# A change to a kernel

A Trainium2 kernel in Tile. Each change is traced through the code before it is run; then its result is given, and at the end why.

## The inputs

From the reference program:

~~~python
D_MODEL = 1024
BATCH = 1
SEQ = 1024
DEPTH = 1
D_MIX = D_MODEL
HEAD_DIM = 64
ATTN_WIDTH = D_MIX // 2
CONV_WIDTH = D_MIX - ATTN_WIDTH
N_HEADS = ATTN_WIDTH // HEAD_DIM
N_KV_HEADS = 2
GQA_GROUP = N_HEADS // N_KV_HEADS
KV_WIDTH = N_KV_HEADS * HEAD_DIM
N_CONV_GROUPS = CONV_WIDTH // HEAD_DIM
WINDOW = 128
CONV_K = 3
IN_WIDTH = ATTN_WIDTH + 2 * KV_WIDTH + 3 * CONV_WIDTH
N_KEYS = 128
N_EXPERTS = N_KEYS * N_KEYS
PEER_HEADS = 8
PEER_TOPK = 16
D_KEY = 256
D_HALF = D_KEY // 2
PEER_CHUNK = 128
EPS = 1e-6
NEG = -1e30
kernel_name = "hybrid_swa_sink_shortconv_peer_adaln"
_drawn_inputs = setup_inputs
def setup_inputs(seed: int = 0) -> dict:
    key = jax.random.key(seed)
    ks = jax.random.split(key, 20)
    D = D_MODEL
    f32 = jnp.float32
    return {
        "x": jax.random.normal(ks[0], (BATCH, SEQ, D), f32),
        "c": jax.random.normal(ks[1], (BATCH, D), f32),
        "w_ada": jax.random.normal(ks[2], (D, 6 * D), f32) * D ** -0.5,
        "b_ada": jax.random.normal(ks[3], (6 * D,), f32) * 0.02,
        "norm1_g": 1.0 + 0.02 * jax.random.normal(ks[4], (D,), f32),
        "w_in": jax.random.normal(ks[5], (D, IN_WIDTH), f32) * D ** -0.5,
        "b_in": jax.random.normal(ks[6], (IN_WIDTH,), f32) * 0.02,
        "attn_sinks": jax.random.normal(ks[7], (N_HEADS,), f32) * 0.5,
        "conv_w": jax.random.normal(ks[8], (CONV_K, CONV_WIDTH), f32) * CONV_K ** -0.5,
        "attn_out_g": 1.0 + 0.02 * jax.random.normal(ks[9], (ATTN_WIDTH,), f32),
        "conv_out_g": 1.0 + 0.02 * jax.random.normal(ks[10], (CONV_WIDTH,), f32),
        "w_out": jax.random.normal(ks[11], (D_MIX, D), f32) * D_MIX ** -0.5,
        "b_out": jax.random.normal(ks[12], (D,), f32) * 0.02,
        "norm2_g": 1.0 + 0.02 * jax.random.normal(ks[13], (D,), f32),
        "w_query": jax.random.normal(ks[14], (D, PEER_HEADS * D_KEY), f32) * D ** -0.5,
        "peer_keys1": jax.random.normal(ks[15], (PEER_HEADS, N_KEYS, D_HALF), f32) * D_HALF ** -0.5,
        "peer_keys2": jax.random.normal(ks[16], (PEER_HEADS, N_KEYS, D_HALF), f32) * D_HALF ** -0.5,
        "peer_u": jax.random.normal(ks[17], (N_EXPERTS, D), f32) * D ** -0.5,
        "peer_v": jax.random.normal(ks[18], (N_EXPERTS, D), f32) * PEER_HEADS ** -0.5,
        "final_g": 1.0 + 0.02 * jax.random.normal(ks[19], (D,), f32),
    }
def setup_inputs(seed=0):
    import zlib
    import numpy as np
    out = dict(_drawn_inputs(seed))
    spreads = {}
    factors = {'norm1_g': 2.99,
     'b_in': 2.671,
     'attn_sinks': 173.701,
     'attn_out_g': 14.636,
     'conv_out_g': 14.258,
     'b_out': 10.459,
     'norm2_g': 10.682,
     'final_g': 21.519}
    for name, (base, spread) in spreads.items():
        noise = np.random.default_rng([zlib.crc32(name.encode()), seed]).standard_normal(out[name].shape)
        drawn = base * np.exp(spread * noise) if base else spread * noise
        out[name] = __import__('jax').numpy.asarray(drawn.astype(out[name].dtype))
    for name, factor in factors.items():
        out[name] = (out[name] * factor).astype(out[name].dtype)
    return out
~~~

## The kernel

This version passes the check below. Parts that the changes do not touch are left out, as marked.

~~~python
from contextlib import ExitStack
import concourse.bass as bass
import concourse.tile as tile
from concourse import mybir
from concourse.masks import make_identity
from concourse._compat import with_exitstack
F32 = mybir.dt.float32
F32R = mybir.dt.float32r
BF16 = mybir.dt.bfloat16
I32 = mybir.dt.int32
U32 = mybir.dt.uint32
AF = mybir.ActivationFunctionType
ALU = mybir.AluOpType
PSUM = bass.MemoryType.PSUM
P = 128
T = 1024
D = 1024
NT = T // P
NC = D // P
NK = 128
# ... lines 21 to 36 stand in the diff
V_N2 = 74
V_MG = 82
V_CW = 90
V_C = 102
# ... lines 41 to 54 stand in the diff
    tc: tile.TileContext,
    x: bass.AP,
    vecs: bass.AP,
    w_ada: bass.AP,
    b_ada: bass.AP,
    w_in: bass.AP,
# ... lines 61 to 70 left out
):
    nc = tc.nc
    cst = ctx.enter_context(tc.tile_pool(name="cst", bufs=1))
    dr = ctx.enter_context(tc.tile_pool(name="dr", bufs=1, space=bass.MemoryType.DRAM))
# ... lines 75 to 92 left out
    hDH = cst.tile([P, NC, WD], F32R, name="hDH")
    hDL = cst.tile([P, NC, WD], F32R, name="hDL")
    x1_d = [dr.tile([P, D], F32, name=f"x1d{i}") for i in range(NT)]
    h2_d = {i: dr.tile([P, D], F32, name=f"h2d{i}") for i in SPARSE}
    a2_d = dr.tile([1, D], F32, name="a2_d")
    g2_d = dr.tile([1, D], F32, name="g2_d")
    s2_d = dr.tile([1, D], F32, name="s2_d")
    G_d = dr.tile([NTG, P, NK * TG], F32, name="G_d")
    idx = {}
    gates = {}
    def rms_rstd(srcs, dst, junk_pool, name):
        n = len(srcs)
        ss = cst.tile([P, n], F32, tag="ss", name=f"ss_{name}", bufs=2)
        for i, s in enumerate(srcs):
            junk = junk_pool.tile([P, D], BF16, tag="junk", name=f"junk_{name}{i}")
            nc.scalar.activation(junk, s, AF.Square, accum_out=ss[:, i : i + 1])
        rt = cst.tile([P, n], F32, tag="rt", name=f"rt_{name}", bufs=2)
        nc.scalar.activation(rt, ss, AF.Sqrt, scale=1.0 / D, bias=eps)
        nc.vector.reciprocal(dst, rt)
    def top16(vals, v, ix):
        nc.vector.max(v[:, 0:8], vals)
        nc.vector.max_index(ix[:, 0:8], v[:, 0:8], vals)
# ... lines 115 to 128 stand in the diff
        nc.gpsimd.memset(mask, 0.0)
        nc.gpsimd.affine_select(
            mask[:, :P], mask[:, :P], pattern=[[1, P]], compare_op=ALU.is_gt, fill=NEG, base=0, channel_multiplier=-1
        )
        nc.gpsimd.affine_select(
            mask[:, P:], mask[:, P:], pattern=[[-1, P]], compare_op=ALU.is_ge, fill=NEG, base=0, channel_multiplier=1
        )
        sel = fs.tile([P, 8, 16], F32, name="sel")
        nc.gpsimd.memset(sel, 0.0)
        for i in range(8):
            nc.gpsimd.memset(sel[0:64, i, 2 * i : 2 * i + 1], 1.0)
# ... lines 140 to 146 stand in the diff
        nc.gpsimd.iota(
            iotaA, pattern=[[1, 16], [0, 64]], base=0, channel_multiplier=0, allow_small_or_imprecise_dtypes=True
        )
        class Weights:
            def __init__(self, key):
                self.src = [(w_in, k) for k in range(18)] + [(w_out, k) for k in range(NC)]
                self.src += [(w_query, k) for k in range(16)]
                self.key, self.at, self.ready = key, 0, []
# ... lines 155 to 160 left out
                raw = fs.tile([P, NC, P], F32, tag="wraw", name=f"raw_{name}", bufs=2)
                nc.sync.dma_start(raw.rearrange("p c j -> p (c j)"), dram[k])
                H = fs.tile([P, NC, P], F32R, tag="wH", name=f"H_{name}", bufs=2)
# ... lines 164 to 173 left out
        class Front:
            def __init__(self, tiles, chunks, hH, hL, pool, key):
                self.tiles, self.hH, self.hL, self.fp, self.key = tiles, hH, hL, pool, key
                self.n = len(tiles)
# ... lines 178 to 183 stand in the diff
                return self.fp.tile([P, 512], F32, tag="s", name=name, bufs=4)
            def big(self, name):
                return self.fp.tile([P, 8 * self.W], F32, tag="big", name=name, bufs=2)
            def lin(self, name):
# ... lines 188 to 194 stand in the diff
                            nc.tensor.matmul(
                                ps[:, :w], wt[:, c, :], h[:, c, o : o + w], start=(k == 0), stop=(k == 3 * NC - 1)
                            )
                            k += 1
                    res.append((slice(o, o + w), ps[:, :w], a, n))
# ... lines 200 to 203 left out
            def norm_T(self, xb, rstd, A, sh, name):
                for i in range(self.n):
                    nc.vector.tensor_scalar(xb[:, i, :], xb[:, i, :], rstd[:, i : i + 1], None, op0=ALU.mult)
# ... lines 207 to 213 stand in the diff
                            )
                        nc.scalar.activation(
                            hf[:, o : o + w], pt[:, :w], AF.Identity, scale=A[:, c : c + 1], bias=sh[:, c : c + 1]
# ... lines 217 to 223 left out
            def att_scores(self, j, qo):
# ... lines 225 to 229 left out
                def small(tag):
                    return cst.tile([P, 8], F32, tag=tag, name=f"{tag}{i}", bufs=2)
                mx = small("mx")
# ... lines 233 to 239 stand in the diff
                                ps[:, jj * 256 : jj * 256 + wd],
                                qo[pr, 2 * m2 + jj, q0 : q0 + P],
# ... lines 242 to 274 left out
                for m2, kv, s in S:
                    for jj in range(2):
                        h = 4 * kv + 2 * m2 + jj
                        nc.vector.tensor_scalar(s[:, jj, lo:], s[:, jj, lo:], ri[:, h : h + 1], None, op0=ALU.mult)
# ... lines 279 to 289 stand in the diff
                                    m = 2 * m2 + jj
                                    nc.tensor.transpose(
                                        pt[:, m * P : (m + 1) * P], s[:, jj, half * P : (half + 1) * P], ident
                                    )
                        pT = self.fp.tile([P, 512], F32, tag="pT", name=f"pTs{i}_{kv}{half}", bufs=2)
# ... lines 295 to 303 left out
            def run(self, extra=None, dense=True, modulate1=None):
                key, fp, W, n = self.key, self.fp, self.W, self.n
                t0 = self.tiles[0]
                xb = self.load_x("xa")
                rstd1 = cst.tile([P, n], F32, tag="rstd1", name=f"rstd1_{key}")
                rms_rstd([xb[:, i, :] for i in range(n)], rstd1, fp, f"n1_{key}")
# ... lines 310 to 316 stand in the diff
                    bias = vec[:, V_BIN + blk : V_BIN + blk + 1]
# ... lines 318 to 324 stand in the diff
                        elif blk == B_K:
                            o = t0 * P + sl.start
# ... lines 327 to 333 stand in the diff
                                )
# ... lines 335 to 341 stand in the diff
                    for kind in range(3):
                        blk = 6 + 3 * cb + kind
                        if kind != 2:
                            if nxt < n and pend is None:
# ... lines 346 to 352 stand in the diff
                            for sl, ps, a, nn in res:
                                nc.scalar.activation(cc[:, sl], ps, AF.Identity, bias=bias)
                        elif kind == 1:
                            z = self.tmp(f"z{key}_{cb}")
# ... lines 357 to 369 left out
                        else:
                            for sl, ps, a, nn in res:
                                nc.vector.scalar_tensor_tensor(
                                    mixr[:, 4 + cb, sl], ps, bias, cv[:, sl], op0=ALU.add, op1=ALU.mult
                                )
                        if pend is not None:
                            self.att_out(pend[0], qo, pend[1])
# ... lines 377 to 387 stand in the diff
                    for (o, w, a, _), ps in zip(self.chunks, pss):
                        nc.tensor.matmul(ps[:16, :w], sel[:, m, :], sq[:, o : o + w], start=(m == 0), stop=(m == 7))
                for (o, w, a, _), ps in zip(self.chunks, pss):
                    nc.scalar.activation(hr[:, o : o + w], ps[:16, :w], AF.Sqrt, scale=1.0 / 64, bias=eps[:16, :])
                    nc.vector.reciprocal(hr[:, o : o + w], hr[:, o : o + w])
# ... lines 393 to 399 stand in the diff
                            mixr[:, m, o : o + w],
                            vec[:, V_MG + m : V_MG + m + 1],
                            pb[:, :w],
                            op0=ALU.mult,
# ... lines 404 to 420 stand in the diff
                            )
                        xs = x1[:, a : a + nn, m * P : (m + 1) * P]
# ... lines 423 to 429 stand in the diff
                    nc.sync.dma_start(x1_d[i], x1[:, j, :])
                self.norm_T(x1, rstd2, A2, acol[:, 24:32], "b")
                if not dense:
                    bc = self.big(f"bc{key}")
                    nc.sync.dma_start(bc[:, 0:D], a2_d[0].partition_broadcast(P))
                    nc.sync.dma_start(bc[:, D : 2 * D], s2_d[0].partition_broadcast(P))
                    for j, i in enumerate(self.tiles):
# ... lines 437 to 443 stand in the diff
                    nc.sync.dma_start(ky, keysT[hs])
# ... lines 445 to 454 stand in the diff
                                qq[:, (a + i) * P : (a + i + 1) * P],
                                ky,
# ... lines 457 to 461 left out
                    for j, i in enumerate(self.tiles):
                        if hs == 0:
                            tb[i] = sl_.tile([P, 2, 16, 8], BF16, tag="tb", name=f"tb{i}", bufs=ND)
                        if s == 0:
                            tvs[j] = sl_.tile([P, 2, 16], F32, tag=f"tv{j}", name=f"tv{i}_{h}", bufs=2)
                        ti = sl_.tile([P, 16], U32, tag="ti", name=f"ti{i}_{hs}", bufs=4)
                        top16(S[:, j * P : (j + 1) * P], tvs[j][:, s, :], ti)
# ... lines 469 to 475 stand in the diff
                scv[i] = sl_.tile([P, 8, 16], F32, tag="scv", name=f"scv{i}", bufs=ND)
                ci[i] = sl_.tile([P, 8, 16], U32, tag="ci", name=f"ci{i}", bufs=ND)
            cand = sl_.tile([P, 80], F32, tag="cand", name=f"cand{i}_{h}", bufs=2)
            v1, v2 = tv[:, 0, :], tv[:, 1, :]
            nc.vector.tensor_scalar(cand[:, 0:16], v2, v1[:, 0:1], None, op0=ALU.add)
            nc.vector.tensor_tensor(
# ... lines 482 to 484 left out
                op=ALU.add,
            )
            nc.vector.tensor_scalar(cand[:, 72:80], v1[:, 8:16], v2[:, 0:1], None, op0=ALU.add)
            top16(cand, scv[i][:, h, :], ci[i][:, h, :])
        def select(i):
            sc_ = scv[i]
            gt = cst.tile([P, P], F32, tag="gates", name=f"gates{i}", bufs=len(SPARSE))
            g3 = gt.rearrange("p (k h) -> p h k", h=8)
            nc.vector.tensor_tensor(g3, sc_, sc_[:, :, 0:1].to_broadcast([P, 8, 16]), op=ALU.subtract)
            nc.scalar.activation(gt, gt, AF.Exp)
            gsu = sl_.tile([P, 8], F32, tag="gs", name=f"gs{i}")
            nc.vector.tensor_reduce(gsu, g3, axis=mybir.AxisListType.X, op=ALU.add)
            nc.vector.reciprocal(gsu, gsu)
            gk = gt.rearrange("p (k h) -> p k h", h=8)
            nc.vector.tensor_tensor(gk, gk, gsu.unsqueeze(1).to_broadcast([P, 16, 8]), op=ALU.mult)
# ... lines 500 to 502 left out
            t0 = sl_.tile([P, P], U32, tag="t0", name=f"t0_{i}")
# ... lines 504 to 518 left out
            for s, cc in ((0, ca), (1, cb)):
                e = sl_.tile([P, P], F32, tag=f"e{s}", name=f"e{i}{s}", bufs=2)
                for q in range(2):
                    sl = slice(64 * q, 64 * q + 64)
# ... lines 523 to 530 left out
                    for m in (8, 4, 2):
                        nc.vector.tensor_tensor(eq[:, 0:m, :], eq[:, 0:m, :], eq[:, m : 2 * m, :], op=ALU.add)
                    nc.vector.tensor_tensor(e[:, sl], eq[:, 0, :], eq[:, 1, :], op=ALU.add)
                ef.append(e)
            return ef
# ... lines 536 to 542 stand in the diff
                    if kk == 0:
                        nc.vector.tensor_scalar(acc, w[:, 0, :], sc[:, 0:1], None, op0=ALU.mult)
                    else:
                        nc.vector.scalar_tensor_tensor(
                            acc, w[:, k, :], sc[:, kk : kk + 1], acc, op0=ALU.mult, op1=ALU.add
# ... lines 548 to 561 stand in the diff
        def modulate1(fp):
            for n in range(4):
                ada_col(n, ada_acc(fp, n))
            nc.vector.scalar_tensor_tensor(
                A1, acol[:, 8:16], 1.0, vec[:, V_N1 : V_N1 + NC], op0=ALU.add, op1=ALU.mult
            )
        def ada_rest(fp, n):
            acc = ada_acc(fp, n)
            hs = slice((n % 2) * 512, (n % 2) * 512 + 512)
            if n < 10:
                ada_col(n, acc)
            if n == 5:
                nc.vector.tensor_mul(gb, acol[:, 16:24], vec[:, V_BO : V_BO + NC])
            elif n in (6, 7):
                r = fp.tile([P, 512], F32, tag="adar", name=f"adar{n}")
                ada_row(fp, n, acc, r)
                nc.sync.dma_start(s2_d[:, hs], r[0:1, :])
            elif n in (8, 9):
                r = fp.tile([P, 512], F32, tag="adar", name=f"adar{n}")
                ada_row(fp, n, acc, r)
                n2 = fp.tile([P, 512], F32, tag="adaacc", name=f"n2_{n}", bufs=2)
                nc.sync.dma_start(n2, norm2_g[hs].partition_broadcast(P))
                nc.vector.scalar_tensor_tensor(r, r, 1.0, n2, op0=ALU.add, op1=ALU.mult)
                nc.sync.dma_start(a2_d[:, hs], r[0:1, :])
                if n == 9:
                    nc.vector.scalar_tensor_tensor(
                        A2, acol[:, 32:40], 1.0, vec[:, V_N2 : V_N2 + NC], op0=ALU.add, op1=ALU.mult
                    )
            elif n >= 10:
# ... lines 591 to 600 stand in the diff
            gT = gg.tile([P, P], F32, tag="gT", name=f"gT{i}", bufs=2)
            nc.scalar.copy(eT.rearrange("p a b -> p (a b)"), pt[:, : 2 * P])
            nc.scalar.copy(gT, pt[:, 2 * P : 3 * P])
            tg0 = DENSE.index(i) * (P // TG)
            for tg in range(P // TG):
                stg = gg.tile([P, NK, TG], F32, tag="stg", name=f"stg{i}_{tg}")
                for q in range(TG // 4):
                    t0 = tg * TG + q * 4
                    oh2 = gg.tile([P, 4, NK], F32, tag="oh2", name=f"oh2_{i}_{t0}", bufs=2)
                    nc.vector.tensor_tensor(
                        oh2,
                        iota4.rearrange("p e t -> p t e"),
                        eT[:, 1, t0 : t0 + 4].unsqueeze(2).to_broadcast([P, 4, NK]),
                        op=ALU.is_equal,
                    )
                    oh1 = gg.tile([P, NK, 4], BF16, tag="oh1", name=f"oh1_{i}_{t0}", bufs=2)
                    nc.vector.tensor_tensor(
                        oh1, iota4, eT[:, 0, t0 : t0 + 4].unsqueeze(1).to_broadcast([P, NK, 4]), op=ALU.is_equal
                    )
                    og = gg.tile([P, 4, NK], F32, tag="og", name=f"og_{i}_{t0}", bufs=2)
                    nc.gpsimd.tensor_tensor(
                        og,
                        oh1.rearrange("p e t -> p t e"),
# ... lines 624 to 630 stand in the diff
                        )
                    nc.scalar.copy(
                        stg[:, :, q * 4 : q * 4 + 4].rearrange("p e t -> p t e"),
                        ps.rearrange("p (t e) -> p t e", t=4),
# ... lines 635 to 731 stand in the diff
        Gt = {}
        def load_G(k):
            g = dp.tile([P, NTG, CB * TG], F32, tag="G", name=f"Gb{k}", bufs=2)
            nc.sync.dma_start(
                g, G_d.rearrange("g p f -> p g f")[:, :, k * CB * TG : (k + 1) * CB * TG]
# ... lines 737 to 746 left out
        def load_V(b, hf):
            L = dp.tile([P, 512], F32R, tag="VL", name=f"VL{b}_{hf}", bufs=2 * CB)
            raw = dp.tile([P, 512], F32, tag="V", name=f"V{b}_{hf}", bufs=2)
            nc.sync.dma_start(raw, peer_v[b * P : (b + 1) * P, hf * 512 : hf * 512 + 512])
            H = dp.tile([P, 512], F32R, tag="VH", name=f"VH{b}_{hf}", bufs=2 * CB)
# ... lines 752 to 758 stand in the diff
                sl = slice(a * P, (a + n) * P)
                ps = ps_d.tile([P, 512], F32, tag="a", name=f"A{b}_{a}")
                k = 0
                for u, h in ((UH, hDH), (UH, hDL), (UL, hDH)):
                    for c in range(NC):
                        nc.tensor.matmul(
# ... lines 765 to 770 stand in the diff
                w3 = w.rearrange("p (g t) -> p g t", t=TG)
                nc.vector.tensor_tensor(w3, w3, g, op=ALU.mult)
                H = dp.tile([P, WD], F32R, tag="WH", name=f"WH{b}", bufs=CB + 1)
                nc.scalar.copy(H, w)
                L = dp.tile([P, WD], F32R, tag="WL", name=f"WL{b}", bufs=CB + 1)
                nc.vector.tensor_tensor(L, w, H.bitcast(F32), op=ALU.subtract)
                Wp[b] = (H, L)
            return post
        def V(k, hf, t):
            hs = slice(hf * 512, hf * 512 + 512)
            ts_ = slice(t * P, (t + 1) * P)
            ps = ps_v.tile([P, 512], F32, tag="v", name=f"V{k}_{hf}_{t}")
            n = 0
            for b in range(k * CB, (k + 1) * CB):
                WH, WL = Wp[b]
                VH, VL = Vp[b, hf]
                for w, v in ((WH, VH), (WH, VL), (WL, VH)):
                    nc.tensor.matmul(ps, w[:, ts_], v, start=(n == 0), stop=(n == 3 * CB - 1))
# ... lines 789 to 797 stand in the diff
        for k in range(nk):
            if k + 1 < nk:
                seq.append(("A", (k + 1) * CB))
            seq += [("V", k, hf, t) for hf in range(2) for t in range(ND)]
# ... lines 802 to 806 left out
        post = None
        for u in seq:
            if u[0] == "A":
                b = u[1]
                if b + 1 < NK:
# ... lines 812 to 818 stand in the diff
                    post()
                    post = None
                nxt, cost, nload = V(k, hf, t), 2.6, 1
            yield cost * 0.5
            if post is not None:
                post()
            post = nxt
            for _ in range(nload):
                if todo:
                    load_V(*todo.pop(0))
            if u[0] == "V" and t == ND - 1 and k + 1 < nk:
# ... lines 830 to 838 stand in the diff
    def cols(v):
        return v.reshape(-1, P).T
# ... lines 841 to 844 left out
        for base in (1280, 1792, 768):
# ... lines 846 to 851 left out
    vecs = np.concatenate(
# ... lines 853 to 862 left out
        axis=1,
# ... lines 864 to 899 left out
~~~

## The check

Each version is built for the chip and then run in the instruction-level simulator with its race detector on. The run must end, and the outputs must be finite and agree with the reference within bounds. A version can fail by a data race, a semaphore race, a deadlock, NaN or inf, wrong values, a read of memory that it has not written, or a refusal by the build. The simulator fills memory that was never written with NaN and refuses most reads of bytes that still belong to an earlier tile. Tile gives a tile its slot at its first write; tiles of one tag take their slots in the order in which the code first writes them, while other ready work may be reordered; a deadlock over slots is found when the kernel is built.

## Change 1, to the kernel above

~~~diff
--- before.py
+++ after.py
@@ -21,16 +21,18 @@
 EPS = 1e-6
 NEG = -1e30
 LOW = -3.0e38
-DENSE = [0, 1, 2, 3, 4]
+SPARSE = [0, 1, 2]
+DENSE = [3, 4, 5, 6, 7]
 DENSE_CH = [(0, 3), (3, 2)]
-SPARSE = [5, 6, 7]
-SPARSE_CH = [(0, 3)]
 ND = len(DENSE)
 WD = ND * P
 TG = 32
 NTG = WD // TG
 CB = 4
-SPREAD = 1.03
+SPREAD = 0.96
+RATE_F = 0.4
+RATE_G = 0.6
+ORDERED = {mybir.EngineType.PE, mybir.EngineType.DVE, mybir.EngineType.Activation, mybir.EngineType.Pool}
 V_BADA = 0
 V_BIN = 48
 V_N1 = 66
@@ -41,14 +43,19 @@
 V_BO = 110
 V_NCOL = 118
 B_K = 4
-def merge(*streams):
-    live = [[0.0, float(total), gen] for gen, total in streams]
-    while live:
-        s = min(live, key=lambda e: e[0] / e[1])
-        try:
-            s[0] += next(s[2])
-        except StopIteration:
-            live.remove(s)
+class Beside:
+    def __init__(self, gen):
+        self.gen, self.due, self.done = gen, 0.0, 0
+    def run(self, cost, rate):
+        self.due += cost * rate
+        while self.due >= 1.0 and self.gen is not None:
+            self.due -= 1.0
+            self.done += 1
+            if next(self.gen, None) is None:
+                self.gen = None
+    def rest(self):
+        while self.gen is not None:
+            self.run(1.0, 1.0)
 @with_exitstack
 def block_kernel(
     ctx: ExitStack,
@@ -115,14 +122,16 @@
         nc.vector.match_replace(vals, v[:, 0:8], vals, LOW)
         nc.vector.max(v[:, 8:16], vals)
         nc.vector.max_index(ix[:, 8:16], v[:, 8:16], vals)
+    gp = ctx.enter_context(tc.tile_pool(name="gp", bufs=6))
+    gs = ctx.enter_context(tc.tile_pool(name="gs", bufs=1))
     with ExitStack() as fctx:
         sl_ = fctx.enter_context(tc.tile_pool(name="sl", bufs=1))
-        fs_ctx = fctx.enter_context(ExitStack())
-        fs = fs_ctx.enter_context(tc.tile_pool(name="fs", bufs=1))
-        ps_a = fctx.enter_context(tc.tile_pool(name="ps_a", bufs=4, space=PSUM))
-        ps_t = fctx.enter_context(tc.tile_pool(name="ps_t", bufs=4, space=PSUM))
-        def bank(pool, name):
-            return pool.tile([P, 512], F32, tag="b", name=name)
+        fs = fctx.enter_context(tc.tile_pool(name="fs", bufs=1))
+        pctx = ExitStack()
+        ps_a = pctx.enter_context(tc.tile_pool(name="ps_a", bufs=4, space=PSUM))
+        ps_t = pctx.enter_context(tc.tile_pool(name="ps_t", bufs=4, space=PSUM))
+        def bank(which, name):
+            return (ps_a if which == "a" else ps_t).tile([P, 512], F32, tag="b", name=name)
         kT = fs.tile([P, T], F32, name="kT")
         vt = fs.tile([P, NT, P], F32, name="vt")
         mask = fs.tile([P, 2 * P], F32, name="mask")
@@ -140,7 +149,7 @@
             nc.gpsimd.memset(sel[64:128, i, 2 * i + 1 : 2 * i + 2], 1.0)
         selT = fs.tile([16, 8, P], F32, name="selT")
         for i in range(8):
-            pt = bank(ps_t, f"selT_ps{i}")
+            pt = bank("t", f"selT_ps{i}")
             nc.tensor.transpose(pt[:16, :P], sel[:, i, :], ident)
             nc.vector.tensor_copy(selT[:, i, :], pt[:16, :P])
         iotaA = sl_.tile([P, 16, 64], BF16, name="iotaA")
@@ -178,6 +187,7 @@
                 self.W = self.n * P
                 self.chunks = [(a * P, n * P, a, n) for a, n in chunks]
                 self.weights = Weights(key)
+                self.cost = sum(24 * (w / 2350.0 + 0.014) for _, w, _, _ in self.chunks)
             def tmp(self, name):
                 return self.fp.tile([P, self.W + 2], F32, tag="t", name=name, bufs=5)
             def sq(self, name):
@@ -188,7 +198,7 @@
                 H, L = self.weights.take()
                 res = []
                 for o, w, a, n in self.chunks:
-                    ps = bank(ps_a, f"lin_{self.key}{name}_{a}")
+                    ps = bank("a", f"lin_{self.key}{name}_{a}")
                     k = 0
                     for wt, h in ((H, self.hH), (H, self.hL), (L, self.hH)):
                         for c in range(NC):
@@ -207,7 +217,7 @@
                 for c in range(NC):
                     hf = self.tmp(f"hf_{self.key}{name}_{c}")[:, : self.W]
                     for o, w, a, n in self.chunks:
-                        pt = bank(ps_t, f"nT_{self.key}{name}_{c}_{a}")
+                        pt = bank("t", f"nT_{self.key}{name}_{c}_{a}")
                         for i in range(n):
                             nc.tensor.transpose(
                                 pt[:, i * P : (i + 1) * P], xb[:, a + i, c * P : (c + 1) * P], ident
@@ -233,7 +243,7 @@
                 S = []
                 for m2 in range(2):
                     for kv in range(2):
-                        ps = bank(ps_t, f"S{i}_{m2}{kv}")
+                        ps = bank("t", f"S{i}_{m2}{kv}")
                         pr = slice(64 * kv, 64 * kv + 64)
                         for jj in range(2):
                             nc.tensor.matmul(
@@ -279,11 +289,11 @@
                 return S
             def att_out(self, j, qo, S):
                 i = self.tiles[j]
-                po = bank(ps_a, f"po{i}")
+                po = bank("a", f"po{i}")
                 halves = (0, 1) if i > 0 else (1,)
                 for kv in range(2):
                     for half in halves:
-                        pt = bank(ps_t, f"pT{i}_{kv}{half}")
+                        pt = bank("t", f"pT{i}_{kv}{half}")
                         for m2, kv_, s in S:
                             if kv_ == kv:
                                 for jj in range(2):
@@ -310,7 +320,7 @@
                 if modulate1 is not None:
                     modulate1()
                 self.norm_T(xb, rstd1, A1, acol[:, 0:8], "a")
-                yield 1.0
+                yield 3.0
                 mixr = self.big(f"mixr{key}").rearrange("p (m t) -> p m t", m=8)
                 qo = mixr[:, 0:4, :]
                 for blk in range(6):
@@ -318,7 +328,7 @@
                     if blk == B_K + 1:
                         vT = self.tmp(f"vT{key}")
                     res = self.lin(f"in{blk}")
-                    yield 0.9
+                    yield 0.9 * self.cost
                     for sl, ps, a, nn in res:
                         if blk < 4:
                             nc.scalar.activation(mixr[:, blk, sl], ps, AF.Identity, bias=bias)
@@ -327,7 +337,7 @@
                             nc.scalar.activation(kT[:, o : o + nn * P], ps, AF.Identity, bias=bias)
                         else:
                             nc.scalar.activation(vT[:, sl], ps, AF.Identity, bias=bias)
-                            pt = bank(ps_t, f"vt{key}{a}")
+                            pt = bank("t", f"vt{key}{a}")
                             for i in range(nn):
                                 nc.tensor.transpose(
                                     pt[:, i * P : (i + 1) * P], vT[:, (a + i) * P : (a + i + 1) * P], ident
@@ -335,7 +345,7 @@
                             nc.scalar.copy(
                                 vt[:, t0 + a : t0 + a + nn, :].rearrange("p a b -> p (a b)"), pt[:, : nn * P]
                             )
-                    yield 0.1
+                    yield 0.1 * self.cost
                 pend = None
                 nxt = 0
                 for cb in range(4):
@@ -346,7 +356,7 @@
                                 pend = (nxt, self.att_scores(nxt, qo))
                                 nxt += 1
                         res = self.lin(f"in{blk}")
-                        yield 0.9
+                        yield 0.9 * self.cost
                         bias = vec[:, V_BIN + blk : V_BIN + blk + 1]
                         if kind == 0:
                             cc = self.tmp(f"cc{key}_{cb}")
@@ -377,11 +387,11 @@
                             pend = None
                         if extra:
                             extra.pop(0)()
-                        yield 0.1
+                        yield 0.1 * self.cost
                 while extra:
                     extra.pop(0)()
                 hr = fp.tile([16, W], F32, tag="hr", name=f"hr{key}")
-                pss = [bank(ps_a, f"hss{key}{a}") for _, _, a, _ in self.chunks]
+                pss = [bank("a", f"hss{key}{a}") for _, _, a, _ in self.chunks]
                 for m in range(8):
                     sq = self.tmp(f"sq{key}_{m}")[:, :W]
                     nc.scalar.activation(sq, mixr[:, m, :], AF.Square)
@@ -393,7 +403,7 @@
                 for m in range(8):
                     hf = self.tmp(f"mf{key}_{m}")[:, :W]
                     for o, w, a, _ in self.chunks:
-                        pb = bank(ps_t, f"hb{key}_{m}_{a}")
+                        pb = bank("t", f"hb{key}_{m}_{a}")
                         nc.tensor.matmul(pb[:, :w], selT[:, m, :], hr[:, o : o + w], start=True, stop=True)
                         nc.vector.scalar_tensor_tensor(
                             hf[:, o : o + w],
@@ -404,17 +414,17 @@
                             op1=ALU.mult,
                         )
                     self.put(m, hf)
-                yield 1.0
+                yield 3.0
                 x1 = self.load_x("x1")
                 for m in range(NC):
                     o = self.tmp(f"os{key}_{m}")
                     res = self.lin(f"o{m}")
-                    yield 0.9
+                    yield 0.9 * self.cost
                     for sl, ps, a, nn in res:
                         nc.scalar.activation(
                             o[:, sl], ps, AF.Identity, scale=acol[:, 16 + m : 17 + m], bias=gb[:, m : m + 1]
                         )
-                        pt = bank(ps_t, f"oT{key}_{m}_{a}")
+                        pt = bank("t", f"oT{key}_{m}_{a}")
                         for i in range(nn):
                             nc.tensor.transpose(
                                 pt[:, i * P : (i + 1) * P], o[:, (a + i) * P : (a + i + 1) * P], ident
@@ -423,7 +433,7 @@
                         nc.vector.tensor_tensor(
                             xs, xs, pt[:, : nn * P].rearrange("p (a b) -> p a b", b=P), op=ALU.add
                         )
-                    yield 0.1
+                    yield 0.1 * self.cost
                 rstd2 = cst.tile([P, n], F32, tag="rstd2", name=f"rstd2_{key}")
                 rms_rstd([x1[:, i, :] for i in range(n)], rstd2, fp, f"n2_{key}")
                 for j, i in enumerate(self.tiles):
@@ -437,7 +447,7 @@
                         nc.vector.tensor_tensor(x1[:, j, :], x1[:, j, :], bc[:, 0:D], op=ALU.mult)
                         nc.vector.tensor_tensor(x1[:, j, :], x1[:, j, :], bc[:, D : 2 * D], op=ALU.add)
                         nc.sync.dma_start(h2_d[i], x1[:, j, :])
-                yield 1.0
+                yield 3.0
                 tvs = {}
                 for hs in range(16):
                     ky = fs.tile([P, P], F32, tag="key", name=f"key{key}_{hs}", bufs=3)
@@ -445,10 +455,10 @@
                     qq = self.tmp(f"qqs{key}_{hs}")
                     S = self.tmp(f"Sk{key}_{hs}")
                     res = self.lin(f"q{hs}")
-                    yield 0.9
+                    yield 0.9 * self.cost
                     for sl, ps, a, nn in res:
                         nc.scalar.copy(qq[:, sl], ps)
-                        pk = bank(ps_t, f"pk{key}_{hs}_{a}")
+                        pk = bank("t", f"pk{key}_{hs}_{a}")
                         for i in range(nn):
                             nc.tensor.matmul(
                                 pk[:, i * P : (i + 1) * P],
@@ -469,7 +479,7 @@
                         nc.gpsimd.tensor_copy(tb[i][:, s, :, h], ti)
                         if s == 1:
                             pairs_head(i, h, tvs[j])
-                    yield 0.1
+                    yield 0.1 * self.cost
         scv, ci, tb = {}, {}, {}
         def pairs_head(i, h, tv):
             if h == 0:
@@ -536,7 +546,7 @@
         def ada_acc(fp, n):
             acc = fp.tile([P, 512], F32, tag="adaacc", name=f"adaacc{n}", bufs=2)
             for q in range(4):
-                w = fp.tile([P, 2, 512], F32, tag="wada", name=f"wada{n}_{q}", bufs=4)
+                w = gp.tile([P, D], F32, tag="row", name=f"wada{n}_{q}").rearrange("p (k f) -> p k f", k=2)
                 nc.sync.dma_start(w, w_ada[n, :, 2 * q : 2 * q + 2, :])
                 for k in range(2):
                     kk = 2 * q + k
@@ -548,14 +558,14 @@
                         )
             return acc
         def ada_col(n, acc):
-            pt = bank(ps_t, f"ada_c{n}")
+            pt = bank("t", f"ada_c{n}")
             for j in range(4):
                 nc.tensor.matmul(pt[:, j : j + 1], acc[:, j * P : (j + 1) * P], ones[:, 0:1], start=True, stop=True)
             nc.vector.tensor_add(
                 acol[:, 4 * n : 4 * n + 4], pt[:, 0:4], vec[:, V_BADA + 4 * n : V_BADA + 4 * n + 4]
             )
         def ada_row(fp, n, acc, dst):
-            pb = bank(ps_t, f"ada_b{n}")
+            pb = bank("t", f"ada_b{n}")
             nc.tensor.matmul(pb, ones, acc, start=True, stop=True)
             nc.sync.dma_start(dst, b_ada[n * 512 : n * 512 + 512].partition_broadcast(P))
             nc.vector.tensor_add(dst, dst, pb)
@@ -591,10 +601,13 @@
                 r = fp.tile([P, 512], F32, tag="adar", name=f"adar{n}")
                 ada_row(fp, n, acc, r)
                 nc.sync.dma_start(g2_d[:, hs], r[0:1, :])
-        def dense_gates(gg, i):
+        def dense_gates(gg, tiles):
+            for i in tiles:
+                yield from dense_gates1(gg, i)
+        def dense_gates1(gg, i):
             e1, e2 = select(i)
             yield 10.0
-            pt = bank(ps_t, f"eT{i}")
+            pt = bank("t", f"eT{i}")
             for k, s in enumerate((e1, e2, gates[i])):
                 nc.tensor.transpose(pt[:, k * P : (k + 1) * P], s, ident)
             eT = gg.tile([P, 2, P], BF16, tag="eT", name=f"eT{i}", bufs=2)
@@ -624,7 +637,7 @@
                         gT[:, t0 : t0 + 4].unsqueeze(2).to_broadcast([P, 4, NK]),
                         op=ALU.mult,
                     )
-                    ps = bank(ps_t, f"G{i}_{t0}")
+                    ps = bank("t", f"G{i}_{t0}")
                     for k in range(4):
                         nc.tensor.matmul(
                             ps[:, k * NK : (k + 1) * NK], oh2[:, k, :], og[:, k, :], start=True, stop=True
@@ -635,97 +648,110 @@
                     )
                     yield 1.2
                 nc.sync.dma_start(G_d[tg0 + tg], stg.rearrange("p e t -> p (e t)"))
+        def row(name):
+            return gp.tile([P, D], F32, tag="row", name=name)
+        def finish(i, acc):
+            xr = row(f"xr{i}")
+            nc.sync.dma_start(xr, x1_d[i])
+            fg = row(f"fg{i}")
+            nc.sync.dma_start(fg, final_g.partition_broadcast(P))
+            y = row(f"y{i}")
+            nc.sync.dma_start(y, g2_d[0].partition_broadcast(P))
+            nc.vector.tensor_tensor(y, acc, y, op=ALU.mult)
+            nc.vector.tensor_tensor(y, y, xr, op=ALU.add)
+            r = cst.tile([P, 1], F32, tag="rf", name=f"rf{i}", bufs=2)
+            rms_rstd([y], r, gs, f"f{i}")
+            nc.vector.scalar_tensor_tensor(y, y, r, fg, op0=ALU.mult, op1=ALU.mult)
+            nc.sync.dma_start(out[i * P : (i + 1) * P, :], y)
+        def sparse_experts():
+            CH = 8
+            for i in SPARSE:
+                hs = row(f"hs{i}")
+                nc.sync.dma_start(hs, h2_d[i])
+                h2 = ps_g.tile([P, D], F32, tag="h2", name=f"h2_{i}")
+                nc.scalar.copy(h2, hs)
+                acc = ps_g.tile([P, D], F32, tag="acc", name=f"acc{i}")
+                av = gs.tile([P, P], F32, tag="av", name=f"av{i}", bufs=2)
+                wv = gs.tile([P, P], F32, tag="wv", name=f"wv{i}", bufs=2)
+                def gather(src, j, name):
+                    t = row(name)
+                    nc.gpsimd.indirect_dma_start(
+                        out=t,
+                        out_offset=None,
+                        in_=src,
+                        in_offset=bass.IndirectOffsetOnAxis(ap=idx[i][:, j : j + 1], axis=0),
+                    )
+                    return t
+                def dot(j):
+                    u = gather(peer_u, j, f"u{i}_{j}")
+                    nc.vector.scalar_tensor_tensor(u, u, 1.0, h2, op0=ALU.mult, op1=ALU.mult, accum_out=av[:, j : j + 1])
+                def mac(j):
+                    v = gather(peer_v, j, f"v{i}_{j}")
+                    if j == 0:
+                        nc.vector.tensor_scalar(acc, v, wv[:, 0:1], None, op0=ALU.mult)
+                    else:
+                        nc.vector.scalar_tensor_tensor(acc, v, wv[:, j : j + 1], acc, op0=ALU.mult, op1=ALU.add)
+                nch = P // CH
+                for ch in range(nch + 1):
+                    for q in range(CH):
+                        if ch < nch:
+                            dot(ch * CH + q)
+                            yield 1.0
+                    for q in range(CH):
+                        s = slice(ch * CH, ch * CH + CH)
+                        if ch < nch and q == min(2, CH - 2):
+                            nc.scalar.activation(wv[:, s], av[:, s], AF.Gelu)
+                        if ch < nch and q == CH - 1:
+                            nc.vector.tensor_tensor(wv[:, s], wv[:, s], gates[i][:, s], op=ALU.mult)
+                        if ch > 0:
+                            mac((ch - 1) * CH + q)
+                            yield 1.0
+                finish(i, acc)
+        WS = len(SPARSE) * P
         with tc.tile_pool(name="f0", bufs=1) as f0:
+            hSH = f0.tile([P, NC, WS], F32R, name="hSH")
+            hSL = f0.tile([P, NC, WS], F32R, name="hSL")
             rest = [lambda n=n: ada_rest(f0, n) for n in range(4, 12)]
-            fr = Front(DENSE, DENSE_CH, hDH, hDL, f0, "d")
-            for _ in fr.run(extra=rest, modulate1=lambda: modulate1(f0)):
+            fr = Front(SPARSE, [(0, len(SPARSE))], hSH, hSL, f0, "s")
+            for _ in fr.run(extra=rest, modulate1=lambda: modulate1(f0), dense=False):
                 pass
-        with tc.tile_pool(name="f1", bufs=1) as f1, tc.tile_pool(name="gg", bufs=1) as gg:
-            WS = len(SPARSE) * P
-            hSH = f1.tile([P, NC, WS], F32R, name="hSH")
-            hSL = f1.tile([P, NC, WS], F32R, name="hSL")
-            iota4 = gg.tile([P, NK, 4], BF16, name="iota4")
-            nc.gpsimd.iota(
-                iota4, pattern=[[1, NK], [0, 4]], base=0, channel_multiplier=0, allow_small_or_imprecise_dtypes=True
-            )
-            fr = Front(SPARSE, SPARSE_CH, hSH, hSL, f1, "s")
-            def all_gates():
-                for i in DENSE:
-                    yield from dense_gates(gg, i)
-            merge((fr.run(dense=False), 45.0), (all_gates(), ND * (10 + 32 * 1.2)))
-        fs_ctx.close()
+        pctx.close()
+        ps_g = ctx.enter_context(tc.tile_pool(name="ps_g", bufs=1, space=PSUM))
+        pctx = ExitStack()
+        ps_a = pctx.enter_context(tc.tile_pool(name="ps_a2", bufs=2, space=PSUM))
+        ps_t = pctx.enter_context(tc.tile_pool(name="ps_t2", bufs=2, space=PSUM))
         for i in SPARSE:
             e1, e2 = select(i)
             ix = cst.tile([P, P], I32, tag="idx", name=f"idx{i}", bufs=len(SPARSE))
             nc.vector.scalar_tensor_tensor(ix, e1, 128.0, e2, op0=ALU.mult, op1=ALU.add)
             idx[i] = ix
-    gp = ctx.enter_context(tc.tile_pool(name="gp", bufs=6))
-    gs = ctx.enter_context(tc.tile_pool(name="gs", bufs=1))
+        gather = Beside(sparse_experts())
+        gates_of = Beside(iter(()))
+        for q, (a, n) in enumerate(DENSE_CH):
+            sl = slice(a * P, (a + n) * P)
+            tiles = DENSE[a : a + n]
+            if q == 1:
+                gg = fctx.enter_context(tc.tile_pool(name="gg", bufs=1))
+                iota4 = gg.tile([P, NK, 4], BF16, name="iota4")
+                nc.gpsimd.iota(
+                    iota4, pattern=[[1, NK], [0, 4]], base=0, channel_multiplier=0, allow_small_or_imprecise_dtypes=True
+                )
+                gates_of = Beside(dense_gates(gg, prev))
+            prev = tiles
+            with tc.tile_pool(name=f"f{q + 1}", bufs=1) as fq:
+                fr = Front(tiles, [(0, n)], hDH[:, :, sl], hDL[:, :, sl], fq, f"d{q}")
+                for cost in fr.run():
+                    gates_of.run(cost, RATE_G)
+                    gather.run(cost, RATE_F)
+            gates_of.rest()
+        for cost in dense_gates(gg, prev):
+            pass
+        pctx.close()
     dp = ctx.enter_context(tc.tile_pool(name="dp", bufs=1))
     ps_d = ctx.enter_context(tc.tile_pool(name="ps_d", bufs=2, space=PSUM))
     ps_v = ctx.enter_context(tc.tile_pool(name="ps_v", bufs=2, space=PSUM))
-    ps_g = ctx.enter_context(tc.tile_pool(name="ps_g", bufs=1, space=PSUM))
-    def row(name):
-        return gp.tile([P, D], F32, tag="row", name=name)
-    def finish(i, acc):
-        xr = row(f"xr{i}")
-        nc.sync.dma_start(xr, x1_d[i])
-        fg = row(f"fg{i}")
-        nc.sync.dma_start(fg, final_g.partition_broadcast(P))
-        y = row(f"y{i}")
-        nc.sync.dma_start(y, g2_d[0].partition_broadcast(P))
-        nc.vector.tensor_tensor(y, acc, y, op=ALU.mult)
-        nc.vector.tensor_tensor(y, y, xr, op=ALU.add)
-        r = cst.tile([P, 1], F32, tag="rf", name=f"rf{i}", bufs=2)
-        rms_rstd([y], r, gs, f"f{i}")
-        nc.vector.scalar_tensor_tensor(y, y, r, fg, op0=ALU.mult, op1=ALU.mult)
-        nc.sync.dma_start(out[i * P : (i + 1) * P, :], y)
-    def sparse_experts():
-        CH = 8
-        for i in SPARSE:
-            hs = row(f"hs{i}")
-            nc.sync.dma_start(hs, h2_d[i])
-            h2 = ps_g.tile([P, D], F32, tag="h2", name=f"h2_{i}")
-            nc.scalar.copy(h2, hs)
-            acc = ps_g.tile([P, D], F32, tag="acc", name=f"acc{i}")
-            av = gs.tile([P, P], F32, tag="av", name=f"av{i}", bufs=2)
-            wv = gs.tile([P, P], F32, tag="wv", name=f"wv{i}", bufs=2)
-            def gather(src, j, name):
-                t = row(name)
-                nc.gpsimd.indirect_dma_start(
-                    out=t,
-                    out_offset=None,
-                    in_=src,
-                    in_offset=bass.IndirectOffsetOnAxis(ap=idx[i][:, j : j + 1], axis=0),
-                )
-                return t
-            def dots(ch):
-                for j in range(ch * CH, ch * CH + CH):
-                    u = gather(peer_u, j, f"u{i}_{j}")
-                    nc.vector.scalar_tensor_tensor(
-                        u, u, 1.0, h2, op0=ALU.mult, op1=ALU.mult, accum_out=av[:, j : j + 1]
-                    )
-                    yield 1.0
-                s = slice(ch * CH, ch * CH + CH)
-                nc.scalar.activation(wv[:, s], av[:, s], AF.Gelu)
-                nc.gpsimd.tensor_tensor(wv[:, s], wv[:, s], gates[i][:, s], op=ALU.mult)
-            def macs(ch):
-                for j in range(ch * CH, ch * CH + CH):
-                    v = gather(peer_v, j, f"v{i}_{j}")
-                    if j == 0:
-                        nc.vector.tensor_scalar(acc, v, wv[:, 0:1], None, op0=ALU.mult)
-                    else:
-                        nc.vector.scalar_tensor_tensor(acc, v, wv[:, j : j + 1], acc, op0=ALU.mult, op1=ALU.add)
-                    yield 1.0
-            nch = P // CH
-            for ch in range(nch + 1):
-                if ch < nch:
-                    yield from dots(ch)
-                if ch > 0:
-                    yield from macs(ch - 1)
-            finish(i, acc)
+    acc_d = dp.tile([P, ND, D], F32, name="acc_d")
     def dense_experts():
-        acc = dp.tile([P, ND, D], F32, name="acc_d")
         Up = {}
         Wp = {}
         Vp = {}
@@ -752,7 +778,7 @@
             nc.scalar.copy(H, raw)
             nc.gpsimd.tensor_tensor(L, raw, H.bitcast(F32), op=ALU.subtract)
             Vp[b, hf] = (H, L)
-        def A(b):
+        def A(b, before):
             UH, UL = Up.pop(b)
             w = dp.tile([P, WD], F32, tag="W", name=f"W{b}", bufs=2)
             for a, n in DENSE_CH:
@@ -765,6 +791,8 @@
                             ps[:, : n * P], u[:, c, :], h[:, c, sl], start=(k == 0), stop=(k == 3 * NC - 1)
                         )
                         k += 1
+                if a == 0 and before is not None:
+                    before()
                 nc.scalar.activation(w[:, sl], ps[:, : n * P], AF.Gelu)
             def post():
                 g = Gt[b // CB][:, :, (b % CB) * TG : (b % CB + 1) * TG]
@@ -789,9 +817,9 @@
                     n += 1
             def post():
                 if k == 0:
-                    nc.vector.tensor_copy(acc[:, t, hs], ps)
+                    nc.vector.tensor_copy(acc_d[:, t, hs], ps)
                 else:
-                    nc.vector.tensor_tensor(acc[:, t, hs], acc[:, t, hs], ps, op=ALU.add)
+                    nc.vector.tensor_tensor(acc_d[:, t, hs], acc_d[:, t, hs], ps, op=ALU.add)
             return post
         nk = NK // CB
         seq = [("A", b) for b in range(CB)]
@@ -812,7 +840,8 @@
                     load_U(b + 1)
                 if b % CB == 1 and b // CB + 1 < nk:
                     load_G(b // CB + 1)
-                nxt, cost, nload = A(b), 7.3, 2
+                nxt, cost, nload = A(b, post), 7.3, 2
+                post = None
             else:
                 _, k, hf, t = u
                 if (k + 1) * CB - 1 not in Wp:
@@ -830,9 +859,14 @@
                 todo += [(b, hf) for b in range((k + 1) * CB, (k + 2) * CB)]
             yield cost * 0.5
         post()
+    left = len(SPARSE) * 256 - gather.done
+    total = NK * (7.3 + 2.6 * 2 * ND / CB) * SPREAD
+    with tc.manual_schedule(engines=ORDERED):
+        for cost in dense_experts():
+            gather.run(cost, left / total)
+        gather.rest()
         for t, i in enumerate(DENSE):
-            finish(i, acc[:, t, :])
-    merge((dense_experts(), NK * (7.3 + 2.6 * 2 * ND / CB)), (sparse_experts(), 256.0 * len(SPARSE) * SPREAD))
+            finish(i, acc_d[:, t, :])
 def _layout(inp):
     import numpy as np
     a = {k: np.asarray(v) for k, v in inp.items()}
~~~

### Trace

1. The diff, in order.
 - Constants: SPARSE becomes [0, 1, 2] and DENSE [3, 4, 5, 6, 7]; two rates and an ORDERED engine set are added.
 - `merge` is replaced by `Beside`.
 - `gp` and `gs` open before the front; `fs` lasts until `fctx` ends; PSUM pools move to `pctx`; `bank` takes a letter.
 - `Front` gets `self.cost`, and its yields are scaled.
 - `wada` moves to `gp` tag `row`.
 - `dense_gates` takes a list of tiles.
 - `finish` and `sparse_experts` move up; the gate multiply moves from gpsimd to vector.
 - Front order is now sparse (`f0`), `select` of the sparse tiles, then dense fronts `f1` and `f2` beside gathers and gates.
 - `ps_g` opens before `ps_a2`/`ps_t2`. `A` takes `before`. The expert phase runs in `tc.manual_schedule`.

2. Does attention read K or V of a tile before it is written? `kT` and `vt` are in `fs`, open for all three fronts. Fronts run on tiles 0-2, 3-5, 6-7. Tile 3 looks back at tile 2 and tile 6 at tile 5, each written by an earlier front; `V` and `K` blocks 4 and 5 precede the scores. It closes.

3. PSUM banks. First stage: 4 + 4 = 8. After `pctx.close()`: `h2` [128, 1024] fp32 is 4 KiB, two banks; `acc` two; `ps_a2` two; `ps_t2` two: 8. Last stage: 4 + `ps_d` 2 + `ps_v` 2 = 8. A front now has one chunk, so `lin` holds one bank and `po` one more. `hss` takes one. The four score banks of `att_scores` rotate inside the loop; the lines that drain them are partly left out. The stack order holds: `ps_a`/`ps_t` close before `ps_g` opens.

4. Operands. `nc.vector.tensor_tensor(wv[:, s], wv[:, s], gates[i][:, s], ...)` is all SBUF. `dot` has one PSUM tensor input, `h2`; `mac` has one, `acc`. The Trainium skill's PSUM page allows a VectorE instruction at most one PSUM tensor input, and that is kept. `finish` multiplies `acc` (PSUM) by `y` (SBUF), one again.

5. The modulation rows. The sparse front with `dense=False` reads `a2_d` and `s2_d`. Those come from `ada_rest` 6 to 9, in `extra`; 12 (cb, kind) trips pop 8 entries before the `x1` stage. `bc` is `big`, 8 * 384 = 3072 wide, and 2048 is used. It closes.

6. `post` in `A`. `A(0, None)` leaves `post` None, then `post = nxt` after the yield. `A(1, post)` calls it at the first chunk, after the matmuls are queued. For a `V` unit following `A`, `post` is non-None. The final `post()` belongs to a `V`. It closes.

7. `scv`, `ci`, `tb` have `bufs=ND` = 5. Tiles 0, 1, 2 take slots 0-2; 3, 4 take 3, 4; 5, 6, 7 come back to 0, 1, 2. The sparse tiles' last readers are in `select`, which is issued before front d0. These rotate freely.

8. `select` also writes a tile in `cst`: `gt = cst.tile([P, P], F32, tag="gates", ..., bufs=len(SPARSE))`, three slots. Who takes them, in what order? The old code ran all five dense selects first; each was read by `nc.tensor.transpose(..., s, ident)` and freed, and the sparse three came last and kept the slots. Now `for i in SPARSE: e1, e2 = select(i)` runs first: gates0, gates1, gates2 hold slots 0, 1, 2. The next select is `dense_gates1(gg, 3)`, whose gates3 needs slot 0, so all accessors of gates0 must be done.

9. When is gates0 last read? By the multiply for ch = 15, q = 7 of tile 0. Units: ch 0 gives 8, ch 1 to 14 give 16 each, total 232; ch 15 adds 8 dots (240), and q = 7 follows seven more macs, after unit 247. How many units have been issued before gates3's first write? Front d0: cost 24 * (384/2350 + 0.014) = 4.26; 42 `lin` calls give about 179, plus 9: 188. Times RATE_F 0.4 is 75. At q = 1 `gates_of` begins, so gates3 is written in the code near unit 75. Front d1: 24 * (256/2350 + 0.014) = 2.95, times 42 plus 9 is about 133, times 0.4 is 53. At the end of both fronts about 128 units are out. So the multiply of ch 15 lies in none of the front code.

10. Could the scheduler pull that multiply ahead, since ready work may be reordered? It is issued by `gather.run(cost, left / total)` under `with tc.manual_schedule(engines=ORDERED)`, and ORDERED contains DVE. left = 768 - 128 = 640; total = 128 * (7.3 + 6.5) * 0.96 = 1696; rate 0.377. The 119 missing units need about 315 of dense cost. Within the first 7.3 or so, `A(0)` is followed by `post`, which does `nc.vector.tensor_tensor(w3, w3, g, op=ALU.mult)` on DVE. In that ordered stream this stands before the ch 15 multiply.

11. What does that DVE multiply need? `g` comes from `Gt`, loaded from `G_d`. `G_d` for group 0 is written from `stg` of tile 3, built from `gT`, the transpose of gates3. The chain is: gates3 write -> slot of gates0 -> ch 15 multiply on DVE -> earlier `post` multiply on the ordered DVE -> `G_d` -> gates3. That is a cycle.

12. Does it break elsewhere? Lines 500 to 502 are left out, but `gates[i]` is read both by `dense_gates1` and `sparse_experts`, and the only printed `gates` tile is this `gt` with three slots. Even without the enforced order, `dp` opens over space of `sl`, `fs` and `gg`, so the dense stage also waits on the gate stage. Gathers alone need none of it, but the ordered stream blocks them.

13. Space: `f0` shrinks from W = 640 to 384, `wada` (16 KiB) leaves it, and `gp` adds 24 KiB; `f2` with `gg` is narrower than before. Growth is small.

14. Weighing: operands, banks and the other rotations hold. The three `gates` slots are all held by sparse tiles whose readers come after the dense gates in the code, and this holds on every schedule. The forecast is that the build finds a slot deadlock.

Verdict before the run: it deadlocks (chance of passing: 5 in 100).

### Result

The version deadlocked.

~~~text
DeadlockException: Deadlock detected!
Tile keyd1_3_8841 (needed by I-8842, InstDMACopy from kernel.py::454) is waiting for a slot of tag 'key' of pool 'fs' (bufs=3); all of that tag's slots are held by keyd1_0_8576, keyd1_1_8663, keyd1_2_8756.
Tile gates3_6445 (needed by I-6446, InstTensorTensor from kernel.py::503) is waiting for a slot of tag 'gates' of pool 'cst' (bufs=3); all of that tag's slots are held by gates0_3148, gates1_3204, gates2_3260.
Tile H_d1_9_7175 (needed by I-7177, InstTensorCopy from kernel.py::174) is waiting for a slot of tag 'wH' of pool 'fs' (bufs=2); all of that tag's slots are held by H_d1_7_6939, H_d1_8_7085.
Tile raw_d1_11_7304 (needed by I-7305, InstDMACopy from kernel.py::171) is waiting for a slot of tag 'wraw' of pool 'fs' (bufs=2); all of that tag's slots are held by raw_d1_10_7234, raw_d1_9_7173.
If the tiles on a line above must be live at the same time, raise bufs= for their tag or give some of them another tag.
  line 930, in kernel: with _tile.TileContext(nc) as tc:
~~~

## Trying a fix

Step 8 names the fault. In the message, gates3_6445 waits on tag 'gates' (bufs=3), held by gates0_3148, gates1_3204 and gates2_3260. The keyd1, H_d1_9 and raw_d1_11 lines are likely front d1 stalled behind the eT3 bank. Dense gates need slots of their own.

~~~diff
--- before.py
+++ after.py
@@ -499,5 +499,6 @@
         def select(i):
             sc_ = scv[i]
-            gt = cst.tile([P, P], F32, tag="gates", name=f"gates{i}", bufs=len(SPARSE))
+            g_pool, g_bufs = (cst, len(SPARSE)) if i in SPARSE else (sl_, 2)
+            gt = g_pool.tile([P, P], F32, tag="gates", name=f"gates{i}", bufs=g_bufs)
             g3 = gt.rearrange("p (k h) -> p h k", h=8)
             nc.vector.tensor_tensor(g3, sc_, sc_[:, :, 0:1].to_broadcast([P, 8, 16]), op=ALU.subtract)
~~~

The sparse gates keep three slots in cst; the dense gates rotate through two in sl, each freed after its transpose, so gates3 no longer waits for tile 0's gathers. The cost is 1 KiB per partition during the fronts only, where f0 has become narrower. The remaining risks are the two-bank pools with left-out score drains and the manual schedule, neither of which the stopped build has proved, and the space totals with that 1 KiB added. A pass is more likely than not. Chance of passing: 73 in 100.

The patched version was refused by the build.

~~~text
ValueError: Not enough space for pool "f0" with 77.15625 kb per partition, max_allocated=0 in MemoryType.SB. There was 76.75 kb per partition left
  Pool allocated at kernel.py:712
  line 932, in kernel: block_kernel(tc, *args)
~~~

### A second try, on top of the first

The first try's slot fault was not tested again: the build now stops earlier, at a pool's space, so that patch fell short in where it put the tiles. Pool 'f0' asks for 77.15625 kb per partition and 76.75 are left, a gap of 0.40625. The patch's two [P, P] F32 tiles are 512 bytes each per partition, 1 kb in all, in sl, which is open while f0 is. Without them 77.75 would be left and f0 would fit. A repair has to give the dense gates slots in a pool that is not open beside f0. All dense selects are reached through dense_gates1(gg, i), and gg opens only at q == 1, after f0 and f1 have closed. So the dense gates belong in gg, and cst keeps its three sparse slots.

~~~diff
--- before.py
+++ after.py
@@ -497,7 +497,6 @@
             nc.vector.tensor_scalar(cand[:, 72:80], v1[:, 8:16], v2[:, 0:1], None, op0=ALU.add)
             top16(cand, scv[i][:, h, :], ci[i][:, h, :])
-        def select(i):
+        def select(i, g_pool=cst, g_bufs=len(SPARSE)):
             sc_ = scv[i]
-            g_pool, g_bufs = (cst, len(SPARSE)) if i in SPARSE else (sl_, 2)
             gt = g_pool.tile([P, P], F32, tag="gates", name=f"gates{i}", bufs=g_bufs)
             g3 = gt.rearrange("p (k h) -> p h k", h=8)
@@ -607,5 +606,5 @@
                 yield from dense_gates1(gg, i)
         def dense_gates1(gg, i):
-            e1, e2 = select(i)
+            e1, e2 = select(i, gg, 2)
             yield 10.0
             pt = bank("t", f"eT{i}")
~~~

With sl back at its old size, f0 should find 77.75 kb for its 77.15625. The printed gg tiles come to about 29 kb, and f2 lacks the 24 kb of hSH and hSL and has W = 256, so f2 beside gg should fit. Gates3 finds a free slot in gg, and each later one waits only for earlier transposes. The ordered expert phase is still unproved behind the deadlock, so some risk stays. Chance of passing: 77 in 100.

The patched version passed the check.

The pass confirms the separate dense slots and that `f0`, the fronts and `dp` fit; it was not run on a chip. The patch removes the shared slots that the message reports and gives up no part of the change. The second try's "A repair has to give the dense gates slots in a pool that is not open beside f0" was too strict: one 512-byte slot in `sl_` would have left 77.25 kb for the 77.15625 of `f0`. The first try's likely stall "behind the eT3 bank" was a guess: the transpose of `e1` can first write that bank, and `G3_0` likely blocks. With the two gates tiles `gg` comes to about 30 kb.

## Why change 1 failed

The deciding rule is slot release: when all of a tag's slots are held, a tile gets a slot only once a holder's accessors are done. It comes from the Tile page, where a tile's release depends on all its accessors. Before the change all dense selects came first, their slots were freed by the `eT` transposes, and the sparse tiles took them last, so three slots were enough.

On a chip. The build stops while the instructions are being ordered, so no program exists and nothing reaches a chip.

The trace in hindsight. The forecast was right. Steps 8 and 9 decided it, and a recount gives the same 42 `lin` calls, 188 and 133 of cost, 75 and 53 units, 640 left and a rate of 0.377.

Step 13's "Growth is small" rests on an incomplete sum: it omits `hSH` and `hSL` in `f0`, 8 * 384 * 4 = 12,288 bytes each, and the `gs` pool. The first try's refusal shows how narrow `f0` is: with that try's 1 KiB taken out of `sl_`, about 0.59 kb is spare.

Steps 10 and 11 rested on an unseen `manual_schedule` keeping code order on DVE. The deadlock fits that but does not print that cycle. Step 14's "on every schedule" is too strong as a ground for a deadlock: late readers alone close no cycle, and step 12 itself says that the gathers need nothing of the gate stage without the ordered stream. Steps 3 and 12 touched left-out lines. The deadlock settles the `gates` slot doubt. The patched version settles the banks, and change 1's own space too, since it only adds two tiles to `gg`.

To carry over. When a change reverses which group of tiles first takes a shared tag, count the tag's slots against the tiles still live at each new request. Find the last accessor of each holder, and check whether every one of them depends on the waiting tile. Put any added slots where the space left at the fullest moment of that pool's life can hold them.
